# A change to a kernel

A Trainium2 kernel in Tile for eight cores. Each change is traced through the code before it is run; then its result is given, and at the end why.

## The inputs

From the reference program:

~~~python
D_MODEL = 1024
BATCH = 1
SEQ = 256
DEPTH = 2
HEAD_DIM = 64
FOX_HEADS = 8
SB_HEADS = 8
DIFF_HEADS = 4
DIFF_VDIM = 2 * HEAD_DIM
FOX_WIDTH = FOX_HEADS * HEAD_DIM
SB_WIDTH = SB_HEADS * HEAD_DIM
DIFF_QK_WIDTH = DIFF_HEADS * 2 * HEAD_DIM
DIFF_V_WIDTH = DIFF_HEADS * DIFF_VDIM
BRANCH_WIDTH = 512
N_BRANCHES = 3
Q_BLOCK = 128
FFN_DIM = 3584
N_EXPERTS = 8
TOP_K = 2
RMS_EPS = 1e-6
ALIBI_MAX_BIAS = 8.0
N_DENSE = (DEPTH + 1) // 2
N_MOE = DEPTH // 2
SPLIT_SIZES = (FOX_WIDTH, FOX_WIDTH, FOX_WIDTH, FOX_HEADS,
               SB_WIDTH, SB_WIDTH, SB_WIDTH,
               DIFF_QK_WIDTH, DIFF_QK_WIDTH, DIFF_V_WIDTH,
               N_BRANCHES * D_MODEL)
IN_DIM = sum(SPLIT_SIZES)
kernel_name = 'hybrid_fox_stickbreak_diffattn_moe_block'
_drawn_inputs = setup_float32
def setup_float32(seed: int = 0) -> dict:
    key = jax.random.key(0)
    ks = jax.random.split(key, 20)
    f32 = jnp.float32
    def nrm(k, shape, s):
        return jax.random.normal(k, shape, f32) * s
    return {
        'x': nrm(ks[0], (BATCH, SEQ, D_MODEL), 1.0),
        'c': nrm(ks[1], (BATCH, D_MODEL), 1.0),
        'w_ada': nrm(ks[2], (DEPTH, 2, D_MODEL, 3 * D_MODEL), D_MODEL ** -0.5),
        'b_ada': nrm(ks[3], (DEPTH, 2, 3 * D_MODEL), 0.01),
        'norm_g': 1.0 + nrm(ks[4], (DEPTH, 4, D_MODEL), 0.02),
        'w_in': nrm(ks[5], (DEPTH, D_MODEL, IN_DIM), D_MODEL ** -0.5),
        'fox_f_bias': 2.0 + nrm(ks[6], (DEPTH, FOX_HEADS), 0.5),
        'diff_lambda': nrm(ks[7], (DEPTH, 4, HEAD_DIM), 0.1),
        'diff_subln_g': 1.0 + nrm(ks[8], (DEPTH, DIFF_VDIM), 0.02),
        'w_branch': nrm(ks[9], (DEPTH, N_BRANCHES, BRANCH_WIDTH, D_MODEL), BRANCH_WIDTH ** -0.5),
        'w_out': nrm(ks[10], (DEPTH, D_MODEL, D_MODEL), D_MODEL ** -0.5),
        'ffn_w_gate': nrm(ks[11], (N_DENSE, D_MODEL, FFN_DIM), D_MODEL ** -0.5),
        'ffn_w_up': nrm(ks[12], (N_DENSE, D_MODEL, FFN_DIM), D_MODEL ** -0.5),
        'ffn_w_down': nrm(ks[13], (N_DENSE, FFN_DIM, D_MODEL), FFN_DIM ** -0.5),
        'moe_router': nrm(ks[14], (N_MOE, D_MODEL, N_EXPERTS), D_MODEL ** -0.5),
        'moe_w_gate': nrm(ks[15], (N_MOE, N_EXPERTS, D_MODEL, FFN_DIM), D_MODEL ** -0.5),
        'moe_w_up': nrm(ks[16], (N_MOE, N_EXPERTS, D_MODEL, FFN_DIM), D_MODEL ** -0.5),
        'moe_w_down': nrm(ks[17], (N_MOE, N_EXPERTS, FFN_DIM, D_MODEL), FFN_DIM ** -0.5),
    }
def setup_float32(seed=0):
    import zlib
    import numpy as np
    out = dict(_drawn_inputs(seed))
    spreads = {}
    factors = {}
    for name, (base, spread) in spreads.items():
        noise = np.random.default_rng([zlib.crc32(name.encode()), seed]).standard_normal(out[name].shape)
        drawn = base * np.exp(spread * noise) if base else spread * noise
        out[name] = __import__('jax').numpy.asarray(drawn.astype(out[name].dtype))
    for name, factor in factors.items():
        out[name] = (out[name] * factor).astype(out[name].dtype)
    return out
def setup_inputs():
    return {k: jnp.asarray(v).astype(jnp.bfloat16) for k, v in setup_float32(0).items()}
~~~

## The kernel

This version passes the check below. Parts that the changes do not touch are left out, as marked.

~~~python
import math
from concourse import mybir
import concourse.bass as bass
from concourse.masks import make_identity
BF = mybir.dt.bfloat16
HF = mybir.dt.float16
F32 = mybir.dt.float32
AF = mybir.ActivationFunctionType
OP = mybir.AluOpType
AX = mybir.AxisListType
C8 = ("core_a", "core_b", "hbm")
G = [list(range(8))]
D = 1024
S = 256
NEG = -60000.0
FT = [0, 128, 256, 320]
I32 = mybir.dt.int32
U32 = mybir.dt.uint32
ET = mybir.EngineType
def input_shard_spec():
    return {
        "w_out": (None, C8, None),
# ... lines 23 to 32 left out
def kernel(tc, ins, outs):
    nc = tc.nc
    out = outs[0]
    pid_sp = nc.sync.partition_id()
    pid_dve = nc.vector.partition_id()
    last = []
    LIMIT = 3.3
    def wload(o, i):
        n = 1
        for d in o.shape:
            n *= d
        cost = 2 * n * (2 if o.shape[-1] < 256 else 1) / 330e3
        ins_ = nc.sync.dma_start(out=o, in_=i)
        tot = cost
        for q in range(len(last) - 1, -1, -1):
            if tot + last[q][1] > LIMIT:
                tc.add_manual_dep(ins_.ins, last[q][0].ins.name,
                                  mybir.DependencyInfo(mybir.DependencyClass.Sync, mybir.DependencyReason.DATA), reason="pace")
                break
            tot += last[q][1]
        last.append((ins_, cost))
        return ins_
    def after(a, b):
        tc.add_manual_dep(a.ins, b.ins.name,
                          mybir.DependencyInfo(mybir.DependencyClass.NoSync, mybir.DependencyReason.DATA), reason="order")
    PE, ACT, DVE = nc.tensor, nc.scalar, nc.vector
    WA, WB = 0, 0
    act = ACT.activation
    def table(f):
        ACT.preload_act_table(f)
    def exp_table():
        ACT.preload_act_table_set("natural_log_exp_and_others")
    with tc.sbuf_pool(name="const", bufs=1) as cp, tc.sbuf_pool(name="wgt", bufs=1) as wp, \
# ... lines 66 to 68 left out
        crow = cp.tile([8, 128], BF, name="crow")
        nc.sync.dma_start(out=crow[:], in_=ins["c"].rearrange("o (k p) -> (o k) p", p=128))
        prow = cp.tile([128, 128], BF, name="prow")
        DVE.memset(prow[:], 0.0)
        ACT.dma_start(out=prow[8:72, :], in_=ins["norm_g"].rearrange("l n (k p) -> (l n k) p", p=128))
        ACT.dma_start(out=prow[72:84, :], in_=ins["b_ada"].rearrange("l h (t p) -> (l h t) p", p=128))
        ACT.dma_start(out=prow[84:86, :], in_=ins["diff_subln_g"][:, :])
        dlam = cp.tile([128, 2, 4, 64], BF, name="dlam")
        ACT.dma_start(out=dlam[:], in_=ins["diff_lambda"].rearrange("l a b -> (l a b)").unsqueeze(0).broadcast_to([128, 512]).rearrange("p (l a b) -> p l a b", l=2, a=4))
        rout = cp.tile([128, 8, 8], BF, name="rout")
        ACT.dma_start(out=rout[:], in_=ins["moe_router"][0].rearrange("(k p) e -> p k e", p=128))
        exp_table()
        x_sb = ap.tile([128, 2, D], BF, name="x_sb", tag="yr")
        for t in range(2):
            wload(x_sb[:, t], ins["x"][0].rearrange("(t p) d -> p t d", p=128)[:, t])
        def slot(nm):
            return wp.tile([128, 12288], BF, name=nm, tag="big", bufs=5)
        wada = {}
        adas = slot("adas")
        def load_ada(l, h):
            t = adas[:, 3072 * (2 * l + h):3072 * (2 * l + h) + 3072].rearrange("p (k f) -> p k f", k=8)
            src = ins["w_ada"][l, h].rearrange("(k p) f -> p k f", p=128)
            for q in range(4):
                wload(t[:, 2 * q:2 * q + 2], src[:, 2 * q:2 * q + 2])
            wada[l, h] = t
        load_ada(0, 0)
        xo = ap.tile([32, D], BF, name="xo", tag="at")
        nc.sync.dma_start(out=xo[:], in_=ins["x"][0, bass.ds(pid_sp * 32, 32), :])
        fb = cp.tile([128, 2], BF, name="fb")
        for l in range(2):
            nc.sync.dma_start(out=fb[:, l:l + 1], in_=ins["fox_f_bias"][l, bass.ds(pid_sp, 1)].unsqueeze(0).broadcast_to([128, 1]))
        identb = cp.tile([128, 128], BF, name="identb")
        make_identity(nc, identb[:])
        ident = cp.tile([128, 128], HF, name="ident")
        make_identity(nc, ident[:])
        def const(name, dt, v, n=128):
            t = cp.tile([128, n], dt, name=name)
            DVE.memset(t[:], v)
            return t
        def sel(t, step, op, fill, base, cm):
            nc.gpsimd.affine_select(out=t[:], in_=t[:], pattern=[[step, t.shape[-1]]], compare_op=op, fill=fill, base=base, channel_multiplier=cm)
        eps = const("eps", F32, 1e-6, 1)
        ones = const("ones", HF, 1.0)
        twos = const("twos", BF, 2.0)
# ... lines 113 to 118 left out
        big = ap.tile([128, 384], F32, name="big", tag="gm")
        DVE.memset(big[:], 0.0)
        sgs = [ap.tile([128, 256], BF, name=f"sgs{i}") for i in range(2)]
        ats = [ap.tile([128, 256], BF, name=f"ats{i}") for i in range(5)]
# ... lines 123 to 126 left out
        sl = ap.tile([128, 4, 256], F32, name="sl", tag="oe")
# ... lines 128 to 133 left out
        iota = cp.tile([128, 512], HF, name="iota")
        nc.gpsimd.iota(iota[:], pattern=[[1, 512]], base=1, channel_multiplier=0, allow_small_or_imprecise_dtypes=True)
        iota8 = cp.tile([128, 8], F32, name="iota8")
        nc.gpsimd.iota(iota8[:], pattern=[[1, 8]], base=0, channel_multiplier=0, allow_small_or_imprecise_dtypes=True)
        def warm(n, w=512):
            if n:
                t = pp.tile([128, 512], F32, name="warm", tag="bank0")
                for _ in range(n):
                    PE.matmul(t[:, 0:w], ident[:], iotaz[:, 0:w], start=True, stop=True)
        W = {}
        def load_mixer(l):
            wi = ins["w_in"][l].rearrange("(k p) f -> p k f", p=128)
            hdp = pid_sp // 2
            sl_ = slot(f"mix{l}")
            o = [0]
            def part(n, k):
                o[0] += n
                return sl_[:, o[0] - n:o[0]].rearrange("p (k f) -> p k f", k=k)
            t2 = part(3072, 8)
            t1 = part(3072, 8)
            t3 = part(3072, 8)
            tb = part(1024, 8)
            tb2 = part(512, 4)
            to = part(1024, 1)[:, 0, :]
            tf = part(8, 8)
            wload(tf, wi[:, :, bass.ds(pid_sp + 1536, 1)])
            def dpart(j, b):
                for q in range(2):
                    wload(t2[:, 4 * q:4 * q + 4, 128 * j:128 * j + 128], wi[:, 4 * q:4 * q + 4, bass.ds(hdp * 128 + b, 128)])
            def hpart(j, b):
                wload(t1[:, :, 64 * j:64 * j + 64], wi[:, :, bass.ds(pid_sp * 64 + b, 64)])
            dpart(0, 3080)
            dpart(1, 3592)
            for j, b in enumerate([0, 1544, 512, 2056]):
                hpart(j, b)
            dpart(2, 4104)
            hpart(4, 1024)
            hpart(5, 2568)
            for j in range(3):
                for q in range(2):
                    wload(t3[:, 4 * q:4 * q + 4, 128 * j:128 * j + 128], wi[:, 4 * q:4 * q + 4, bass.ds(pid_sp * 128 + 4616 + 1024 * j, 128)])
            wload(tb[0:64], ins["w_branch"][l, 0].rearrange("(r p) f -> p r f", p=64))
            wload(tb[64:128], ins["w_branch"][l, 1].rearrange("(r p) f -> p r f", p=64))
            wload(tb2, ins["w_branch"][l, 2].rearrange("(r p) f -> p r f", p=128))
            wload(to, ins["w_out"][l])
            W[l] = (t1, t2, tf, t3, tb, tb2, to)
        def load_ffn(gsrc, usrc, dsrc, nm, clear=False):
            sl_ = slot(f"ffn{nm}")
            t = sl_[:, 0:7168].rearrange("p (k j f) -> p k j f", k=8, j=2)
            g = gsrc.rearrange("(k p) f -> p k f", p=128)
            u = usrc.rearrange("(k p) f -> p k f", p=128)
            for q in range(4):
                wload(t[:, 2 * q:2 * q + 2, 0, :], g[:, 2 * q:2 * q + 2, :])
                wload(t[:, 2 * q:2 * q + 2, 1, :], u[:, 2 * q:2 * q + 2, :])
            d = sl_[:, 7168:7168 + 4096].rearrange("p (k f) -> p k f", k=4)
            if clear:
                DVE.memset(d[0:64, 3, :], 0.0)
            ds_ = dsrc[0:384].rearrange("(k p) f -> p k f", p=128)
            for q in range(3):
                wload(d[:, q:q + 1, :], ds_[:, q:q + 1, :])
            wload(d[64:128, 3, :], dsrc[384:448, :])
            return t, d
        load_mixer(0)
        for (l, h) in [(0, 1), (1, 0), (1, 1)]:
            load_ada(l, h)
        pc_ = pp.tile([128, 1024], BF, name="ppar", tag="bank5")
        PE.transpose(pc_[:, 0:8], crow[:], identb[0:8, 0:8])
        c_sb = cp.tile([128, 8], F32, name="c_sb")
        DVE.tensor_copy(c_sb[:], pc_[:, 0:8])
        cs = cp.tile([128, 8], F32, name="cs")
# ... lines 204 to 207 left out
        csil = cp.tile([128, 8, 2], BF, name="csil")
        DVE.tensor_copy(csil[:, :, 0], cs[:])
        DVE.tensor_tensor(csil[:, :, 1], cs[:], csil[:, :, 0], op=OP.subtract)
        ppar2 = pp.tile([128, 1024], BF, name="ppar2", tag="bank6")
        PE.transpose(ppar2[:, 0:128], prow[:], identb[:])
        par = cp.tile([128, 128], F32, name="par")
# ... lines 214 to 217 left out
        identf = cp.tile([8, 8], F32, name="identf")
        DVE.tensor_copy(identf[:], ident[0:8, 0:8])
        iotaz = cp.tile([128, 512], BF, name="iotaz")
        DVE.memset(iotaz[:], 0.0)
        def ada_mm(ps, i, l, h):
            w = wada[l, h]
            for t in range(3):
                for k in range(8):
                    PE.matmul(ps[:, 6 * i + 2 * t:6 * i + 2 * t + 2], w[:, k, 128 * t:128 * t + 128], csil[:, k, :], start=(k == 0), stop=(k == 7))
        def gather(dst, src, pattern, **kw):
            with tc.collective(replica_groups=G, shared_outs=[dst], sems=1) as cc:
                (r,) = cc.sems
                n = cc.remote_dma_broadcast_einops(dst, src, remote_sem=r, **{kw.get("kind", "repeat"): pattern})
                cc.wait_inc(r, n, acquire=[dst])
        mods = {}
        ss = cp.tile([128, 2], F32, name="ss")
        rs0 = cp.tile([128, 2], F32, name="rs0")
        junk = ap.tile([128, D], F32, name="junk", tag="P")
        xh = ap.tile([128, 2, D], HF, name="xh", tag="yb")
# ... lines 237 to 241 left out
        psa = pp.tile([128, 512], F32, name="ada00", tag="bank7")
        ada_mm(psa, 0, 0, 0)
        ar = cp.tile([128, 3], F32, name="adar00")
        DVE.tensor_reduce(ar[:], psa[:, 0:6].rearrange("p (t a) -> p t a", a=2), axis=AX.X, op=OP.add)
        m0 = cp.tile([128, 3], F32, name="m0")
        DVE.tensor_tensor(m0[:], ar[:], bada[:, 0, :], op=OP.add)
        M0 = cp.tile([128, 24], F32, name="M0")
        gather(M0[:].rearrange("p (r t) -> p r t", t=3), m0[:], "R p t -> S p R t")
        mods[0, 0] = M0[:]
        pxt = [pp.tile([128, 4, 256], HF, name=f"xt{k}", tag=f"bank{k}") for k in range(2)]
# ... lines 252 to 254 left out
        half = DVE.snap(pid_dve % 2)
# ... lines 256 to 258 left out
        mb = cp.tile([128, 256], HF, name="mb")
        DVE.tensor_tensor(mb[:], big[:, bass.ds(128 - half * 128, 256)], sl[:].rearrange("p a b -> p (a b)")[:, bass.ds(hd * 256, 256)], op=OP.add)
        def prep(l, h):
            m = mods[l, h]
            A = cp.tile([128, 8], F32, name=f"A{l}{h}")
            DVE.tensor_scalar_add(A[:], m[:, 8:16], 1.0)
            DVE.tensor_tensor(A[:], A[:], gall[:, l, 2 * h, :], op=OP.mult)
            GG = cp.tile([128, 8], F32, name=f"GG{l}{h}")
            DVE.tensor_tensor(GG[:], m[:, 16:24], gall[:, l, 2 * h + 1, :], op=OP.mult)
            return A, m[:, 0:8], GG
        mp = {(0, 0): prep(0, 0)}
        nlam = cp.tile([128, 2], F32, name="nlam")
        for l in range(2):
            lam_init = 0.8 - 0.6 * math.exp(-0.3 * l)
            pr = sp.tile([128, 2, 64], F32, name="pr")
            dv = dlam[:, l].rearrange("p (a b) f -> p a b f", b=2)
            DVE.tensor_tensor(pr[:], dv[:, :, 0, :], dv[:, :, 1, :], op=OP.mult)
            s2 = sp.tile([128, 2], F32, name="s2")
            DVE.tensor_reduce(s2[:], pr[:], axis=AX.X, op=OP.add)
            act(s2[:], s2[:], AF.Exp)
            DVE.tensor_tensor(nlam[:, l:l + 1], s2[:, 1:2], s2[:, 0:1], op=OP.subtract)
            DVE.tensor_scalar_add(nlam[:, l:l + 1], nlam[:, l:l + 1], -lam_init)
        hT = ap.tile([128, 8, S], HF, name="hT0", tag="hev", bufs=2)
        A, B, _ = mp[0, 0]
# ... lines 283 to 288 left out
        nfb = cp.tile([128, 2], F32, name="nfb")
        DVE.tensor_scalar_mul(nfb[:], fb[:], -1.0)
        xT = cp.tile([128, 8, 32], F32, name="xT")
        sxx = cp.tile([128, 32], F32, name="sxx")
        msm = cp.tile([128, 3, 3], F32, name="msm")
        M3 = cp.tile([128, 3, 24], F32, name="M3")
        rout32 = cp.tile([128, 8, 8], F32, name="rout32")
        def small_setup():
            pt = pp.tile([128, 1024], BF, name="xot", tag="bank6")
            for k in range(8):
                PE.transpose(pt[:, 32 * k:32 * k + 32], xo[:, 128 * k:128 * k + 128], identb[0:32, 0:32])
            DVE.tensor_copy(xT[:].rearrange("p k t -> p (k t)"), pt[:, 0:256])
            own_squares()
            DVE.tensor_copy(rout32[:], rout[:])
        def own_squares():
            sq = sp.tile([128, 8, 32], BF, name="sqx")
            act(sq[:], xT[:], AF.Square)
            st = pp.tile([128, 512], F32, name="stx", tag="bank7")
            for k in range(8):
                PE.matmul(st[:, 0:32], ones[:], sq[:, k, :], start=(k == 0), stop=(k == 7))
            DVE.tensor_copy(sxx[:], st[:, 0:32])
        def later_mods():
            ps = pp.tile([128, 512], F32, name="adas", tag="bank7")
            for i, (l, h) in enumerate([(0, 1), (1, 0), (1, 1)]):
                ada_mm(ps, i, l, h)
            r = cp.tile([128, 9], F32, name="adarr")
            DVE.tensor_reduce(r[:], ps[:, 0:18].rearrange("p (t a) -> p t a", a=2), axis=AX.X, op=OP.add)
            DVE.tensor_tensor(msm[:].rearrange("p a t -> p (a t)"), r[:], bada[:, 1:4, :].rearrange("p a t -> p (a t)"), op=OP.add)
            MM = cp.tile([128, 8, 9], F32, name="MM")
            gather(MM[:], msm[:].rearrange("p a t -> p (a t)"), "R p t -> S p R t")
            return MM
        def later_prep(MM):
            DVE.tensor_copy(M3[:].rearrange("p a (r t) -> p a r t", t=3), MM[:].rearrange("p r (a t) -> p a r t", t=3))
            for i, (l, h) in enumerate([(0, 1), (1, 0), (1, 1)]):
                mods[l, h] = M3[:, i, :]
                mp[l, h] = prep(l, h)
        def bk(v):
            return v.unsqueeze(2).broadcast_to([128, 8, 32])
        def bt(v):
            return v.unsqueeze(1).broadcast_to([128, 8, 32])
        def rsqrt_ms(o, i):
            act(o, i, AF.Ln, scale=1.0 / D, bias=eps[:])
            act(o, o, AF.Exp, scale=-0.5)
        def chain(yps, l, h, nxt, MM=None, warms=(0, 0)):
            y3 = yps.rearrange("p (k t) -> p k t", t=32)
            sqy = sp.tile([128, 8, 32], BF, name="sqy")
            act(sqy[:], y3, AF.Square)
            yg = sp.tile([128, 8, 32], F32, name="yg")
            DVE.tensor_tensor(yg[:], y3, bk(mp[l, h][2][:]), op=OP.mult)
            st = pp.tile([128, 512], F32, name="st", tag="bank7")
            for k in range(8):
                PE.matmul(st[:, 0:32], ones[:], sqy[:, k, :], start=(k == 0), stop=(k == 7))
            r = sp.tile([128, 32], F32, name="rstd")
            if nxt is not None:
                xy = sp.tile([128, 8, 32], BF, name="xy")
                DVE.tensor_tensor(xy[:], xT[:], yg[:], op=OP.mult)
                sgg = sp.tile([128, 8, 32], BF, name="sgg")
                act(sgg[:], yg[:], AF.Square)
                for k in range(8):
                    PE.matmul(st[:, 32:64], ones[:], sgg[:, k, :], start=(k == 0), stop=(k == 7))
                for k in range(8):
                    PE.matmul(st[:, 64:96], twos[:], xy[:, k, :], start=(k == 0), stop=(k == 7))
            rsqrt_ms(r[:], st[:, 0:32])
            if nxt is None:
                DVE.tensor_tensor(yg[:], yg[:], bt(r[:]), op=OP.mult)
                DVE.tensor_tensor(xT[:], xT[:], yg[:], op=OP.add)
                return
            early = MM is None
            xa = sp.tile([128, 8, 32], F32, name="xa")
            ya_ = sp.tile([128, 8, 32], F32, name="yga")
            if early:
                A, B, _ = mp[nxt]
                DVE.tensor_tensor(xa[:], xT[:], bk(A[:]), op=OP.mult)
                DVE.tensor_tensor(ya_[:], yg[:], bk(A[:]), op=OP.mult)
            q = sp.tile([128, 32], F32, name="qs")
            DVE.tensor_tensor(q[:], st[:, 32:64], r[:], op=OP.mult)
            DVE.tensor_tensor(q[:], q[:], st[:, 64:96], op=OP.add)
            DVE.tensor_tensor(q[:], q[:], r[:], op=OP.mult)
            DVE.tensor_tensor(q[:], q[:], sxx[:], op=OP.add)
            r2 = sp.tile([128, 32], F32, name="rstd2")
            rsqrt_ms(r2[:], q[:])
# ... lines 370 to 372 left out
            else:
# ... lines 374 to 376 left out
                A, B, _ = mp[nxt]
                DVE.tensor_tensor(xa[:], xT[:], bk(A[:]), op=OP.mult)
            DVE.tensor_tensor(xa[:], xa[:], bt(r2[:]), op=OP.mult)
            hm = sp.tile([128, 8, 32], HF, name="hm")
            DVE.tensor_tensor(hm[:], xa[:], bk(B), op=OP.add)
            ev = ap.tile([128, 8, S], HF, name="hev", tag="hev", bufs=2)
            gather(ev[:].rearrange("p k (r t) -> p k r t", t=32), hm[:], "R p k t -> S p k R t")
            lga = None
            if nxt == (1, 1):
                hm32 = sp.tile([128, 8, 32], F32, name="hm32", tag="yga")
                DVE.tensor_tensor(hm32[:], xa[:], bk(B), op=OP.add)
                pl = pp.tile([128, 512], F32, name="pl", tag="bank3")
                for k in range(8):
                    PE.matmul(pl[0:8, 0:32], rout32[:, k, :], hm32[:, k, :], start=(k == 0), stop=(k == 7))
                lgo = sp.tile([8, 32], F32, name="lgo")
                DVE.tensor_copy(lgo[:], pl[0:8, 0:32])
                lga = sp.tile([8, 8, 32], F32, name="lga")
                gather(lga[:], lgo[:], "R p t -> S p R t")
            if early:
                DVE.tensor_tensor(yg[:], yg[:], bt(r[:]), op=OP.mult)
                DVE.tensor_tensor(xT[:], xT[:], yg[:], op=OP.add)
            if nxt != (1, 1):
                own_squares()
            warm(warms[1])
            return ev, lga
        def reduce_y(yacc, between=None, warms=0):
            yb = ap.tile([128, 8, 8, 32], HF, name="yb")
            for i in range(4):
                eng = DVE.tensor_copy if i % 2 == 0 else ACT.copy
                eng(yb[:].rearrange("p s k t -> p k s t")[:, 2 * i:2 * i + 2], yacc[i][:].rearrange("p (k s t) -> p k s t", k=2, t=32))
            yr = ap.tile([128, 8, 256], HF, name="yr")
            gather(yr[:], yb[:].rearrange("p s k t -> p s (k t)"), "R p S f -> S p R f", kind="rearrange")
            res = between() if between is not None else None
            warm(warms)
            py = pp.tile([128, 512], F32, name="pyr", tag="bank6")
            for r in range(8):
                PE.matmul(py[:, 0:256], ident[:], yr[:, r, :], start=(r == 0), stop=(r == 7))
            return py[:, 0:256], res
        def accs():
            return [pp.tile([128, 512], F32, name=f"yacc{i}", tag=f"bank{2 + i}") for i in range(4)]
        pid_pe = PE.partition_id()
        half_pe = PE.snap(pid_pe % 2)
        def mixer(l, hT, fill=None):
            t1, t2, tf, t3, tb, tb2, to = W[l]
            lam_init = 0.8 - 0.6 * math.exp(-0.3 * l)
            def bank(b, name, dt=F32):
                return pp.tile([128, 512 if dt == F32 else 1024], dt, name=name, tag=f"bank{b}")
            def acc(o, lhs, rhs):
                for k in range(8):
                    PE.matmul(o, lhs(k), rhs(k), start=(k == 0), stop=(k == 7))
            def mm(o, a, b, start=False, stop=False):
                PE.matmul(o, a, b, start=start, stop=stop, skip_group_check=True)
            def hk(k):
                return hT[:, k, :]
            pf = bank(7, "pf")
            for t in range(2):
                acc(pf[:, t:t + 1], lambda k: hT[:, k, 128 * t:128 * t + 128], lambda k: tf[:, k, :])
            pd = bank(2, "pd")
            acc(pd[:, 0:128], lambda k: t2[:, k, 0:128], lambda k: hT[:, k, bass.ds(half_pe * 128, 128)])
            f1 = sp.tile([128, 2], F32, name="f1")
            DVE.tensor_scalar(f1[:], pf[:, 0:2], -1.0, nfb[:, l:l + 1], op0=OP.mult, op1=OP.add)
            f2 = sp.tile([128, 2], F32, name="f2")
            act(f2[:], f1[:], AF.Abs)
            act(f2[:], f2[:], AF.Exp, scale=-1.0)
            act(f2[:], f2[:], AF.Ln, bias=1.0)
            sf = sp.tile([128, 2], F32, name="sf")
            DVE.scalar_tensor_tensor(sf[:], f1[:], 0.0, f2[:], op0=OP.max, op1=OP.add)
            sfh = sp.tile([128, 2, 2], HF, name="sfh")
            DVE.tensor_copy(sfh[:, 0, :], sf[:])
            DVE.tensor_tensor(sfh[:, 1, :], sf[:], sfh[:, 0, :], op=OP.subtract)
            nsf = sp.tile([128, 4, 128], HF, name="nsf")
            DVE.tensor_copy(nsf[:], sfh[:].rearrange("p a t -> p (a t)").unsqueeze(2).broadcast_to([128, 4, 128]))
            dq = sp.tile([128, 128], HF, name="dq")
            DVE.tensor_scalar_mul(dq[:], pd[:, 0:128], 0.125)
            acc(pd[:, 256:512], lambda k: t2[:, k, 128:256], hk)
            dk = sp.tile([128, 256], HF, name="dk")
            ACT.copy(dk[:], pd[:, 256:512])
            pq = bank(0, "pq")
            acc(pq[:, 0:256], lambda k: t1[:, k, 0:128], hk)
            qT = sp.tile([128, 256], HF, name="qT")
# ... lines 457 to 462 left out
            mx = sp.tile([128, 4], F32, name="mx")
            sm = sp.tile([128, 4], F32, name="sm")
            rc = sp.tile([128, 4], F32, name="rc")
            pde = sp.tile([128, 2, 256], HF, name="pde")
# ... lines 467 to 469 left out
            kT = sp.tile([128, 256], HF, name="kT")
# ... lines 471 to 477 left out
            dgd = sp.tile([128, 2, 128], HF, name="dgd")
# ... lines 479 to 495 left out
            az = sp.tile([128, 384], F32, name="az")
# ... lines 497 to 508 left out
            vd = sp.tile([128, 2, 128], HF, name="vd")
            DVE.tensor_copy(vd[:].rearrange("p a b -> p (a b)"), pv[:, 0:256])
            eTd = sp.tile([128, 256], HF, name="eTd")
            DVE.tensor_copy(eTd[:], pTd[:, 0:256])
            acc(pvs[:, 128:256], lambda k: hT[:, k, 128:256], lambda k: t1[:, k, 256:384])
            spz = sp.tile([128, 384], F32, name="spz")
            DVE.scalar_tensor_tensor(spz[:], pz[:, 0:384], 0.0, az[:], op0=OP.max, op1=OP.add)
            pe = sp.tile([128, 384], HF, name="pe")
# ... lines 517 to 524 left out
            vs = sp.tile([128, 2, 128], HF, name="vs")
            ACT.copy(vs[:].rearrange("p a b -> p (a b)"), pvs[:, 0:256])
            DVE.reciprocal(rc[:, 0:2], sm[:, 0:2])
            dgf = sp.tile([128, 2, 128], HF, name="dgf")
            for j in range(2):
                DVE.tensor_scalar_mul(dgf[:, j, :], ident[:], rc[:, j:j + 1])
            dsq = sp.tile([128, 128], F32, name="dsq")
            dss = sp.tile([128, 1], F32, name="dss")
# ... lines 533 to 539 left out
            ae = sp.tile([128, 384], HF, name="ae")
            act(ae[:], pz[:, 0:384], AF.Exp)
            table(AF.Sigmoid)
            eT = sp.tile([128, 384], HF, name="eT")
            DVE.tensor_copy(eT[:], pTf[:, 0:384])
            odn = sp.tile([128, 128], HF, name="odn")
# ... lines 546 to 553 left out
            od = sp.tile([128, 128], HF, name="od")
            DVE.tensor_scalar(od[:], pot[:, 0:128], subgf[:, l:l + 1], 1.0 - lam_init, op0=OP.mult, op1=OP.mult)
            oex = ap.tile([128, 3072], HF, name="oex", tag="oe")
            oed = oex[:, 0:1024].rearrange("p (r f) -> p r f", r=8)
            oe = oex[:, 1024:3072].rearrange("p (r f) -> p r f", r=8)
            gather(oed, od[:], "R p f -> S p R f")
            osl = sp.tile([128, 256], HF, name="osl")
            DVE.tensor_copy(osl[:], po[:, 0:256])
            gather(oe, osl[:], "R p f -> S p R f")
            pgA = bank(0, "pgA")
            pgB = bank(7, "pgB")
            gm = ap.tile([128, 1536], F32, name="gm", tag="gm")
# ... lines 566 to 586 left out
            mb_ = sp.tile([128, 256], HF, name="mgb")
# ... lines 588 to 593 left out
        ya = mixer(0, hT, small_setup)
        load_mixer(1)
        moew = [load_ffn(ins["moe_w_gate"][0, e], ins["moe_w_up"][0, e], ins["moe_w_down"][0, e], f"m{e}", clear=e == 0) for e in range(8)]
        py, MM = reduce_y(ya, later_mods)
        hh, _ = chain(py, 0, 0, (0, 1), MM, warms=(0, WB))
        table(AF.Silu)
        ya = accs()
        at = ap.tile([128, 4, S], HF, name="at", tag="at")
        wt, wd = ffnw
        def fdown(f):
            p0 = 64 if f == 3 else 0
            for j in range(8):
                PE.matmul(ya[j // 2][:, 256 * (j % 2):256 * (j % 2) + 256], wd[p0:128, f, 128 * j:128 * j + 128], at[p0:128, f, :],
                          start=(f == 0 and j % 2 == 0), stop=(f == 3), skip_group_check=True)
        for f in range(4):
            pg = pp.tile([128, 512], F32, name="pgu", tag=f"bank{f % 2}")
# ... lines 610 to 612 left out
            sg = sp.tile([128, 256], F32, name="sg", bufs=2)
# ... lines 614 to 618 left out
        exp_table()
        py, _ = reduce_y(ya, warms=WA)
        hT, _ = chain(py, 0, 1, (1, 0), warms=(0, WB))
        ya = mixer(1, hT)
        py, _ = reduce_y(ya, warms=WA)
        hh, lga = chain(py, 1, 0, (1, 1), warms=(0, WB))
        gu = [pp.tile([128, 512], F32, name=f"gu{i}", tag=f"bank{i}") for i in range(2)]
        for i in range(2):
            DVE.memset(gu[i][:], 0.0)
        for e in range(1, 5):
            nc.gpsimd.memset(moew[e][1][0:64, 3, :], 0.0)
        hTok = ap.tile([128, 2, D], HF, name="hTok", tag="yr")
        for t in range(2):
            ptk = pp.tile([128, 1024], HF, name="ptk", tag=f"bank{6 + t}")
# ... lines 633 to 636 left out
        prt = pp.tile([128, 512], F32, name="prt", tag="bank2")
# ... lines 638 to 640 left out
        lg = sp.tile([128, 2, 8], F32, name="lg")
        DVE.tensor_copy(lg[:].rearrange("p a b -> p (a b)"), prt[:, 0:16])
        m8 = sp.tile([128, 2, 8], F32, name="m8")
        mi = sp.tile([128, 2, 8], U32, name="mi")
# ... lines 645 to 647 left out
        z2 = sp.tile([128, 2], F32, name="z2")
# ... lines 649 to 651 left out
        mf = sp.tile([128, 2, 2], F32, name="mf")
        DVE.tensor_copy(mf[:], mi[:, :, 0:2])
        iob = iota8[:].unsqueeze(1).broadcast_to([128, 2, 8])
        isk = [sp.tile([128, 2, 8], HF, name=f"is{a}") for a in range(2)]
        for a in range(2):
            DVE.tensor_tensor(isk[a][:], iob, mf[:, :, a:a + 1].broadcast_to([128, 2, 8]), op=OP.is_equal)
        mk = sp.tile([128, 2, 8], HF, name="mk")
        DVE.tensor_tensor(mk[:], isk[0][:], isk[1][:], op=OP.add)
        pos = pp.tile([128, 512], F32, name="pos", tag="bank3")
# ... lines 661 to 665 left out
        ci = sp.tile([1, 8], I32, name="ci")
        DVE.tensor_scalar_max(ci[:], pos[0:1, 16:24], 1.0)
        slot1 = sp.tile([128, 2, 8], F32, name="slot1")
# ... lines 669 to 673 left out
        P = ap.tile([128, 8, 2, 256], BF, name="P", tag="P")
        def onehot(e):
            for t in range(2):
                DVE.tensor_scalar(P[:, e, t, :], iota[:, 0:256], slot1[:, t, e:e + 1], None, op0=OP.is_equal)
        onehot(0)
        _, cnt[ET.DVE] = nc.values_load_multi_w_load_instructions(ci[0:1, :], engines=[ET.DVE], min_val=1, max_val=256, skip_runtime_bounds_check_because=why)
        def shapes(e):
            c = cnt[ET.PE][e]
            PE.move_shape([PE.shape_register(e)], [[(1, c)]])
            c = cnt[ET.Activation][e]
            ACT.move_shape([ACT.shape_register(e), ACT.shape_register(8 + e)], [[(1, c)], [(1, c), (256, 2)]])
            c = cnt[ET.DVE][e]
            DVE.move_shape([DVE.shape_register(e)], [[(1, c), (256, 2)]])
        def dmm(e, o, w, r, **k):
            g = PE.shape_register(e)
            PE.matmul(o.shape_from_register(g), w, r.shape_from_register(g), skip_group_check=True, **k)
        hTg = {}
        def gather_e(e, h_):
            if h_ == 0:
                shapes(e)
                hTg[e] = ap.tile([128, 8, 256], BF, name="hTg", tag="hTg", bufs=2)
            for q in range(2):
                gp = pp.tile([128, 512], F32, name="gp", tag=f"bank{6 + q}")
# ... lines 697 to 711 left out
        w12 = sp.tile([128, 2, 2], F32, name="w12")
        wd_ = sp.tile([128, 2], F32, name="wden")
# ... lines 714 to 716 left out
        ca = sp.tile([128, 16], F32, name="ca")
        cb = sp.tile([128, 16], F32, name="cbb")
# ... lines 719 to 724 left out
        oi = sp.tile([1, 8], I32, name="oi")
        DVE.tensor_scalar_min(oi[:], cb[0:1, 7:15], 512.0)
        _, off = nc.values_load_multi_w_load_instructions(oi[0:1, :], engines=[ET.Activation, ET.DVE], min_val=0, max_val=512, skip_runtime_bounds_check_because="clamped to 512 above")
        pse = sp.tile([128, 2, 8], F32, name="pse")
        DVE.scalar_tensor_tensor(pse[:], pos[:, 0:16].rearrange("p (a b) -> p a b", a=2), 1.0, cb[:, 7:15].unsqueeze(1).broadcast_to([128, 2, 8]), op0=OP.add, op1=OP.add)
        ps12 = sp.tile([128, 2, 2], F32, name="ps12")
        for a in range(2):
            pm = sp.tile([128, 2, 8], F32, name="pm")
# ... lines 733 to 735 left out
        Cmb = ap.tile([128, 4, 256], HF, name="Cmb", tag="hev", bufs=2)
        pcx = []
        def combine_cols(t):
            if t == 0:
                pcx.append(ap.tile([128, 2, 2, 512], HF, name="pc", tag="yb"))
            pc = pcx[0][:, t]
            for a in range(2):
                DVE.tensor_scalar(pc[:, a, :], iota[:], ps12[:, a, t:t + 1], w12[:, a, t:t + 1], op0=OP.is_equal, op1=OP.mult)
            DVE.tensor_tensor(pc[:, 0, :], pc[:, 0, :], pc[:, 1, :], op=OP.add)
        def combine_rows():
            pcs = pp.tile([128, 1024], HF, name="pcs", tag="bank6")
            for t in range(2):
                for s_ in range(4):
                    PE.transpose(pcs[:, 256 * s_ + 128 * t:256 * s_ + 128 * t + 128], pcx[0][:, t, 0, 128 * s_:128 * s_ + 128], ident[:])
            ACT.copy(Cmb[:].rearrange("p a b -> p (a b)"), pcs[:])
        yT = [ap.tile([128, 4, 768], HF, name=f"yT{i}", tag=["oe", "gm"][i]) for i in range(2)]
        ya = accs()
        def gateup(e, f):
            i = (4 * e + f) % 2
            for j in range(2):
                for k in range(8):
                    dmm(e, gu[i][:, 256 * j:256 * j + 256], moew[e][0][:, k, j, FT[f]:FT[f] + 128], hTg[e][:, k, :], start=(k == 0), stop=(k == 7))
            g = ACT.shape_register(e)
            act(sgs[i][:].shape_from_register(g), gu[i][:, 0:256].shape_from_register(g), AF.Silu)
            p0 = 64 if f == 3 else 0
            o = ats[3 + e % 2] if f == 3 else ats[f]
            DVE.tensor_tensor(o[p0:128, :], sgs[i][p0:128, :], gu[i][p0:128, 256:512], op=OP.mult)
        def down(e, f):
            r = ats[3 + e % 2] if f == 3 else ats[f]
            for j in range(8):
                dmm(e, ya[j // 2][:, 256 * (j % 2):256 * (j % 2) + 256], moew[e][1][:, f, 128 * j:128 * j + 128], r[:],
                    start=(f == 0 and j % 2 == 0), stop=(f == 3))
            if f == 3:
                for q in range(4):
                    o = yT[q // 2][:, 2 * (q % 2):2 * (q % 2) + 2, bass.ds(off[e], 256)]
                    (DVE.tensor_copy if q < 2 else nc.scalar.copy)(o, ya[q][:].rearrange("p (a b) -> p a b", a=2))
        for q in range(4):
            ACT.copy(ya[q][:], iotaz[:])
        for i in range(32):
# ... lines 775 to 784 left out
            if i in (8, 12, 16):
                nc.gpsimd.memset(moew[5 + i // 4 - 2][1][0:64, 3, :], 0.0)
# ... lines 787 to 790 left out
        ya = accs()
        yS = ap.tile([128, 4, D], HF, name="yS", tag="P")
        def slots_to_rows(s_):
            pt = pp.tile([128, 1024], HF, name="yst", tag=f"bank{[0, 1, 6, 7][s_]}")
            for j in range(8):
                PE.transpose(pt[:, 128 * j:128 * j + 128], yT[j // 4][:, j % 4, 128 * s_:128 * s_ + 128], ident[:])
            for q in range(2):
                (DVE.tensor_copy if q == 0 else ACT.copy)(yS[:, s_, 512 * q:512 * q + 512], pt[:, 512 * q:512 * q + 512])
        def to_tokens(s_):
            for j in range(8):
                PE.matmul(ya[j // 2][:, 256 * (j % 2):256 * (j % 2) + 256], yS[:, s_, 128 * j:128 * j + 128], Cmb[:, s_, :],
                          start=(s_ == 0 and j % 2 == 0), stop=(s_ == 3), skip_group_check=True)
        for s_ in range(3):
# ... lines 804 to 806 left out
        for s_ in range(1, 4):
            to_tokens(s_)
        exp_table()
        py, _ = reduce_y(ya, warms=WA)
        chain(py, 1, 1, None)
        xb = sp.tile([128, 8, 32], BF, name="xb")
        DVE.tensor_copy(xb[:], xT[:])
        po = pp.tile([128, 1024], BF, name="pout", tag="bank0")
# ... lines 815 to 817 left out
        ob = sp.tile([128, 256], BF, name="ob")
        DVE.tensor_copy(ob[:], po[:, 0:256])
        oall = ap.tile([128, 8, 256], BF, name="oall", tag="hev", bufs=2)
# ... lines 821 to 825 left out
~~~

## The check

Each version is built for the chip and then run in the instruction-level simulator with its race detector on. The run must end, and the outputs must be finite and agree with the reference within bounds. A version can fail by a data race, a semaphore race, a deadlock, NaN or inf, wrong values, a read of memory that it has not written, or a refusal by the build. The simulator fills memory that was never written with NaN and refuses most reads of bytes that still belong to an earlier tile. Tile gives a tile its slot at its first write; tiles of one tag take their slots in the order in which the code first writes them, while other ready work may be reordered; a deadlock over slots is found when the kernel is built.

## Change 1, to the kernel above

~~~diff
--- before.py
+++ after.py
@@ -56,7 +56,7 @@
         tc.add_manual_dep(a.ins, b.ins.name,
                           mybir.DependencyInfo(mybir.DependencyClass.NoSync, mybir.DependencyReason.DATA), reason="order")
     PE, ACT, DVE = nc.tensor, nc.scalar, nc.vector
-    WA, WB = 0, 0
+    WA, WB, WC = 8, 10, 4
     act = ACT.activation
     def table(f):
         ACT.preload_act_table(f)
@@ -70,13 +70,8 @@
         nc.sync.dma_start(out=crow[:], in_=ins["c"].rearrange("o (k p) -> (o k) p", p=128))
         prow = cp.tile([128, 128], BF, name="prow")
         DVE.memset(prow[:], 0.0)
-        ACT.dma_start(out=prow[8:72, :], in_=ins["norm_g"].rearrange("l n (k p) -> (l n k) p", p=128))
-        ACT.dma_start(out=prow[72:84, :], in_=ins["b_ada"].rearrange("l h (t p) -> (l h t) p", p=128))
-        ACT.dma_start(out=prow[84:86, :], in_=ins["diff_subln_g"][:, :])
         dlam = cp.tile([128, 2, 4, 64], BF, name="dlam")
-        ACT.dma_start(out=dlam[:], in_=ins["diff_lambda"].rearrange("l a b -> (l a b)").unsqueeze(0).broadcast_to([128, 512]).rearrange("p (l a b) -> p l a b", l=2, a=4))
         rout = cp.tile([128, 8, 8], BF, name="rout")
-        ACT.dma_start(out=rout[:], in_=ins["moe_router"][0].rearrange("(k p) e -> p k e", p=128))
         exp_table()
         x_sb = ap.tile([128, 2, D], BF, name="x_sb", tag="yr")
         for t in range(2):
@@ -92,8 +87,10 @@
                 wload(t[:, 2 * q:2 * q + 2], src[:, 2 * q:2 * q + 2])
             wada[l, h] = t
         load_ada(0, 0)
+        nc.sync.dma_start(out=prow[8:72, :], in_=ins["norm_g"].rearrange("l n (k p) -> (l n k) p", p=128))
+        nc.sync.dma_start(out=prow[72:84, :], in_=ins["b_ada"].rearrange("l h (t p) -> (l h t) p", p=128))
+        nc.sync.dma_start(out=prow[84:86, :], in_=ins["diff_subln_g"][:, :])
         xo = ap.tile([32, D], BF, name="xo", tag="at")
-        nc.sync.dma_start(out=xo[:], in_=ins["x"][0, bass.ds(pid_sp * 32, 32), :])
         fb = cp.tile([128, 2], BF, name="fb")
         for l in range(2):
             nc.sync.dma_start(out=fb[:, l:l + 1], in_=ins["fox_f_bias"][l, bass.ds(pid_sp, 1)].unsqueeze(0).broadcast_to([128, 1]))
@@ -187,13 +184,14 @@
                 wload(t[:, 2 * q:2 * q + 2, 1, :], u[:, 2 * q:2 * q + 2, :])
             d = sl_[:, 7168:7168 + 4096].rearrange("p (k f) -> p k f", k=4)
             if clear:
-                DVE.memset(d[0:64, 3, :], 0.0)
+                nc.gpsimd.memset(d[0:64, 3, :], 0.0)
             ds_ = dsrc[0:384].rearrange("(k p) f -> p k f", p=128)
             for q in range(3):
                 wload(d[:, q:q + 1, :], ds_[:, q:q + 1, :])
             wload(d[64:128, 3, :], dsrc[384:448, :])
             return t, d
         load_mixer(0)
+        nc.sync.dma_start(out=xo[:], in_=ins["x"][0, bass.ds(pid_sp * 32, 32), :])
         for (l, h) in [(0, 1), (1, 0), (1, 1)]:
             load_ada(l, h)
         pc_ = pp.tile([128, 1024], BF, name="ppar", tag="bank5")
@@ -224,11 +222,15 @@
             for t in range(3):
                 for k in range(8):
                     PE.matmul(ps[:, 6 * i + 2 * t:6 * i + 2 * t + 2], w[:, k, 128 * t:128 * t + 128], csil[:, k, :], start=(k == 0), stop=(k == 7))
-        def gather(dst, src, pattern, **kw):
-            with tc.collective(replica_groups=G, shared_outs=[dst], sems=1) as cc:
-                (r,) = cc.sems
-                n = cc.remote_dma_broadcast_einops(dst, src, remote_sem=r, **{kw.get("kind", "repeat"): pattern})
-                cc.wait_inc(r, n, acquire=[dst])
+        def exchange(*parts):
+            dsts = [p[0] for p in parts]
+            with tc.collective(replica_groups=G, shared_outs=dsts, sems=len(parts)) as cc:
+                sems = list(cc.sems)
+                inc = [cc.remote_dma_broadcast_einops(d, s_, remote_sem=r, **{kind: pat}) for (d, s_, kind, pat), r in zip(parts, sems)]
+                for d, r, n in zip(dsts, sems, inc):
+                    cc.wait_inc(r, n, acquire=[d])
+        def gather(dst, src, pattern):
+            exchange((dst, src, "repeat", pattern))
         mods = {}
         ss = cp.tile([128, 2], F32, name="ss")
         rs0 = cp.tile([128, 2], F32, name="rs0")
@@ -268,16 +270,6 @@
             return A, m[:, 0:8], GG
         mp = {(0, 0): prep(0, 0)}
         nlam = cp.tile([128, 2], F32, name="nlam")
-        for l in range(2):
-            lam_init = 0.8 - 0.6 * math.exp(-0.3 * l)
-            pr = sp.tile([128, 2, 64], F32, name="pr")
-            dv = dlam[:, l].rearrange("p (a b) f -> p a b f", b=2)
-            DVE.tensor_tensor(pr[:], dv[:, :, 0, :], dv[:, :, 1, :], op=OP.mult)
-            s2 = sp.tile([128, 2], F32, name="s2")
-            DVE.tensor_reduce(s2[:], pr[:], axis=AX.X, op=OP.add)
-            act(s2[:], s2[:], AF.Exp)
-            DVE.tensor_tensor(nlam[:, l:l + 1], s2[:, 1:2], s2[:, 0:1], op=OP.subtract)
-            DVE.tensor_scalar_add(nlam[:, l:l + 1], nlam[:, l:l + 1], -lam_init)
         hT = ap.tile([128, 8, S], HF, name="hT0", tag="hev", bufs=2)
         A, B, _ = mp[0, 0]
         for k in range(8):
@@ -288,6 +280,8 @@
                 act(hT[:, k, :], src, AF.Identity, scale=A[:, k:k + 1], bias=B[:, k:k + 1])
         nfb = cp.tile([128, 2], F32, name="nfb")
         DVE.tensor_scalar_mul(nfb[:], fb[:], -1.0)
+        ACT.dma_start(out=dlam[:], in_=ins["diff_lambda"].rearrange("l a b -> (l a b)").unsqueeze(0).broadcast_to([128, 512]).rearrange("p (l a b) -> p l a b", l=2, a=4))
+        ACT.dma_start(out=rout[:], in_=ins["moe_router"][0].rearrange("(k p) e -> p k e", p=128))
         xT = cp.tile([128, 8, 32], F32, name="xT")
         sxx = cp.tile([128, 32], F32, name="sxx")
         msm = cp.tile([128, 3, 3], F32, name="msm")
@@ -315,8 +309,7 @@
             DVE.tensor_reduce(r[:], ps[:, 0:18].rearrange("p (t a) -> p t a", a=2), axis=AX.X, op=OP.add)
             DVE.tensor_tensor(msm[:].rearrange("p a t -> p (a t)"), r[:], bada[:, 1:4, :].rearrange("p a t -> p (a t)"), op=OP.add)
             MM = cp.tile([128, 8, 9], F32, name="MM")
-            gather(MM[:], msm[:].rearrange("p a t -> p (a t)"), "R p t -> S p R t")
-            return MM
+            return MM, (MM[:], msm[:].rearrange("p a t -> p (a t)"), "repeat", "R p t -> S p R t")
         def later_prep(MM):
             DVE.tensor_copy(M3[:].rearrange("p a (r t) -> p a r t", t=3), MM[:].rearrange("p r (a t) -> p a r t", t=3))
             for i, (l, h) in enumerate([(0, 1), (1, 0), (1, 1)]):
@@ -343,13 +336,15 @@
                 xy = sp.tile([128, 8, 32], BF, name="xy")
                 DVE.tensor_tensor(xy[:], xT[:], yg[:], op=OP.mult)
                 sgg = sp.tile([128, 8, 32], BF, name="sgg")
+                rsqrt_ms(r[:], st[:, 0:32])
                 act(sgg[:], yg[:], AF.Square)
+                st2 = pp.tile([128, 512], F32, name="st2", tag="bank1")
                 for k in range(8):
-                    PE.matmul(st[:, 32:64], ones[:], sgg[:, k, :], start=(k == 0), stop=(k == 7))
+                    PE.matmul(st2[:, 32:64], ones[:], sgg[:, k, :], start=(k == 0), stop=(k == 7))
                 for k in range(8):
-                    PE.matmul(st[:, 64:96], twos[:], xy[:, k, :], start=(k == 0), stop=(k == 7))
-            rsqrt_ms(r[:], st[:, 0:32])
+                    PE.matmul(st2[:, 64:96], twos[:], xy[:, k, :], start=(k == 0), stop=(k == 7))
             if nxt is None:
+                rsqrt_ms(r[:], st[:, 0:32])
                 DVE.tensor_tensor(yg[:], yg[:], bt(r[:]), op=OP.mult)
                 DVE.tensor_tensor(xT[:], xT[:], yg[:], op=OP.add)
                 return
@@ -361,8 +356,8 @@
                 DVE.tensor_tensor(xa[:], xT[:], bk(A[:]), op=OP.mult)
                 DVE.tensor_tensor(ya_[:], yg[:], bk(A[:]), op=OP.mult)
             q = sp.tile([128, 32], F32, name="qs")
-            DVE.tensor_tensor(q[:], st[:, 32:64], r[:], op=OP.mult)
-            DVE.tensor_tensor(q[:], q[:], st[:, 64:96], op=OP.add)
+            DVE.tensor_tensor(q[:], st2[:, 32:64], r[:], op=OP.mult)
+            DVE.tensor_tensor(q[:], q[:], st2[:, 64:96], op=OP.add)
             DVE.tensor_tensor(q[:], q[:], r[:], op=OP.mult)
             DVE.tensor_tensor(q[:], q[:], sxx[:], op=OP.add)
             r2 = sp.tile([128, 32], F32, name="rstd2")
@@ -380,7 +375,7 @@
             hm = sp.tile([128, 8, 32], HF, name="hm")
             DVE.tensor_tensor(hm[:], xa[:], bk(B), op=OP.add)
             ev = ap.tile([128, 8, S], HF, name="hev", tag="hev", bufs=2)
-            gather(ev[:].rearrange("p k (r t) -> p k r t", t=32), hm[:], "R p k t -> S p k R t")
+            parts = [(ev[:].rearrange("p k (r t) -> p k r t", t=32), hm[:], "repeat", "R p k t -> S p k R t")]
             lga = None
             if nxt == (1, 1):
                 hm32 = sp.tile([128, 8, 32], F32, name="hm32", tag="yga")
@@ -391,13 +386,15 @@
                 lgo = sp.tile([8, 32], F32, name="lgo")
                 DVE.tensor_copy(lgo[:], pl[0:8, 0:32])
                 lga = sp.tile([8, 8, 32], F32, name="lga")
-                gather(lga[:], lgo[:], "R p t -> S p R t")
+                parts.append((lga[:], lgo[:], "repeat", "R p t -> S p R t"))
+            exchange(*parts)
             if early:
                 DVE.tensor_tensor(yg[:], yg[:], bt(r[:]), op=OP.mult)
                 DVE.tensor_tensor(xT[:], xT[:], yg[:], op=OP.add)
+            warm(warms[1])
             if nxt != (1, 1):
                 own_squares()
-            warm(warms[1])
+                warm(warms[0])
             return ev, lga
         def reduce_y(yacc, between=None, warms=0):
             yb = ap.tile([128, 8, 8, 32], HF, name="yb")
@@ -405,8 +402,12 @@
                 eng = DVE.tensor_copy if i % 2 == 0 else ACT.copy
                 eng(yb[:].rearrange("p s k t -> p k s t")[:, 2 * i:2 * i + 2], yacc[i][:].rearrange("p (k s t) -> p k s t", k=2, t=32))
             yr = ap.tile([128, 8, 256], HF, name="yr")
-            gather(yr[:], yb[:].rearrange("p s k t -> p s (k t)"), "R p S f -> S p R f", kind="rearrange")
-            res = between() if between is not None else None
+            parts = [(yr[:], yb[:].rearrange("p s k t -> p s (k t)"), "rearrange", "R p S f -> S p R f")]
+            res = None
+            if between is not None:
+                res, part = between()
+                parts.append(part)
+            exchange(*parts)
             warm(warms)
             py = pp.tile([128, 512], F32, name="pyr", tag="bank6")
             for r in range(8):
@@ -414,8 +415,17 @@
             return py[:, 0:256], res
         def accs():
             return [pp.tile([128, 512], F32, name=f"yacc{i}", tag=f"bank{2 + i}") for i in range(4)]
-        pid_pe = PE.partition_id()
-        half_pe = PE.snap(pid_pe % 2)
+        def lambdas():
+            for l in range(2):
+                lam_init = 0.8 - 0.6 * math.exp(-0.3 * l)
+                pr = sp.tile([128, 2, 64], F32, name="pr")
+                dv = dlam[:, l].rearrange("p (a b) f -> p a b f", b=2)
+                DVE.tensor_tensor(pr[:], dv[:, :, 0, :], dv[:, :, 1, :], op=OP.mult)
+                s2 = sp.tile([128, 2], F32, name="s2")
+                DVE.tensor_reduce(s2[:], pr[:], axis=AX.X, op=OP.add)
+                act(s2[:], s2[:], AF.Exp)
+                DVE.tensor_tensor(nlam[:, l:l + 1], s2[:, 1:2], s2[:, 0:1], op=OP.subtract)
+                DVE.tensor_scalar_add(nlam[:, l:l + 1], nlam[:, l:l + 1], -lam_init)
         def mixer(l, hT, fill=None):
             t1, t2, tf, t3, tb, tb2, to = W[l]
             lam_init = 0.8 - 0.6 * math.exp(-0.3 * l)
@@ -432,7 +442,7 @@
             for t in range(2):
                 acc(pf[:, t:t + 1], lambda k: hT[:, k, 128 * t:128 * t + 128], lambda k: tf[:, k, :])
             pd = bank(2, "pd")
-            acc(pd[:, 0:128], lambda k: t2[:, k, 0:128], lambda k: hT[:, k, bass.ds(half_pe * 128, 128)])
+            acc(pd[:, 0:256], lambda k: t2[:, k, 0:128], hk)
             f1 = sp.tile([128, 2], F32, name="f1")
             DVE.tensor_scalar(f1[:], pf[:, 0:2], -1.0, nfb[:, l:l + 1], op0=OP.mult, op1=OP.add)
             f2 = sp.tile([128, 2], F32, name="f2")
@@ -446,8 +456,10 @@
             DVE.tensor_tensor(sfh[:, 1, :], sf[:], sfh[:, 0, :], op=OP.subtract)
             nsf = sp.tile([128, 4, 128], HF, name="nsf")
             DVE.tensor_copy(nsf[:], sfh[:].rearrange("p a t -> p (a t)").unsqueeze(2).broadcast_to([128, 4, 128]))
+            if l == 0:
+                lambdas()
             dq = sp.tile([128, 128], HF, name="dq")
-            DVE.tensor_scalar_mul(dq[:], pd[:, 0:128], 0.125)
+            DVE.tensor_scalar_mul(dq[:], pd[:, bass.ds(half * 128, 128)], 0.125)
             acc(pd[:, 256:512], lambda k: t2[:, k, 128:256], hk)
             dk = sp.tile([128, 256], HF, name="dk")
             ACT.copy(dk[:], pd[:, 256:512])
@@ -556,10 +568,9 @@
             oex = ap.tile([128, 3072], HF, name="oex", tag="oe")
             oed = oex[:, 0:1024].rearrange("p (r f) -> p r f", r=8)
             oe = oex[:, 1024:3072].rearrange("p (r f) -> p r f", r=8)
-            gather(oed, od[:], "R p f -> S p R f")
             osl = sp.tile([128, 256], HF, name="osl")
             DVE.tensor_copy(osl[:], po[:, 0:256])
-            gather(oe, osl[:], "R p f -> S p R f")
+            exchange((oed, od[:], "repeat", "R p f -> S p R f"), (oe, osl[:], "repeat", "R p f -> S p R f"))
             pgA = bank(0, "pgA")
             pgB = bank(7, "pgB")
             gm = ap.tile([128, 1536], F32, name="gm", tag="gm")
@@ -594,8 +605,8 @@
         ya = mixer(0, hT, small_setup)
         load_mixer(1)
         moew = [load_ffn(ins["moe_w_gate"][0, e], ins["moe_w_up"][0, e], ins["moe_w_down"][0, e], f"m{e}", clear=e == 0) for e in range(8)]
-        py, MM = reduce_y(ya, later_mods)
-        hh, _ = chain(py, 0, 0, (0, 1), MM, warms=(0, WB))
+        py, MM = reduce_y(ya, later_mods, warms=4)
+        hh, _ = chain(py, 0, 0, (0, 1), MM, warms=(3, WB))
         table(AF.Silu)
         ya = accs()
         at = ap.tile([128, 4, S], HF, name="at", tag="at")
@@ -618,15 +629,17 @@
         fdown(3)
         exp_table()
         py, _ = reduce_y(ya, warms=WA)
-        hT, _ = chain(py, 0, 1, (1, 0), warms=(0, WB))
+        hT, _ = chain(py, 0, 1, (1, 0), warms=(3, WB))
         ya = mixer(1, hT)
         py, _ = reduce_y(ya, warms=WA)
-        hh, lga = chain(py, 1, 0, (1, 1), warms=(0, WB))
+        hh, lga = chain(py, 1, 0, (1, 1), warms=(3, WB))
+        def clear(e):
+            DVE.memset(moew[e][1][0:64, 3, :], 0.0)
         gu = [pp.tile([128, 512], F32, name=f"gu{i}", tag=f"bank{i}") for i in range(2)]
         for i in range(2):
             DVE.memset(gu[i][:], 0.0)
-        for e in range(1, 5):
-            nc.gpsimd.memset(moew[e][1][0:64, 3, :], 0.0)
+        clear(1)
+        warm(WC)
         hTok = ap.tile([128, 2, D], HF, name="hTok", tag="yr")
         for t in range(2):
             ptk = pp.tile([128, 1024], HF, name="ptk", tag=f"bank{6 + t}")
@@ -782,8 +795,8 @@
                 combine_cols(i // 4 - 2)
             if i == 15:
                 combine_rows()
-            if i in (8, 12, 16):
-                nc.gpsimd.memset(moew[5 + i // 4 - 2][1][0:64, 3, :], 0.0)
+            if f == 3 and e + 2 < 8:
+                clear(e + 2)
             if i >= 2:
                 down(*divmod(i - 2, 4))
         down(7, 2)
~~~

### Trace

1. The diff, hunk by hunk.
 - `WA, WB, WC = 8, 10, 4` turns on `warm`, which writes a PSUM tile of tag `bank0`.
 - The `prow` loads move from the ACT queue to sync; the `dlam` and `rout` loads stay on ACT and move after `hT0`; the `xo` load moves after `load_mixer(0)`.
 - The clear in `load_ffn` moves from DVE to gpsimd.
 - `exchange` puts several broadcasts into one collective with one semaphore each; `gather` wraps it.
 - The lambda block becomes `lambdas()`, called in `mixer(0)`.
 - `later_mods` returns a part for `exchange` to send.
 - `chain` gets `st2` (tag `bank1`), an earlier `rsqrt_ms`, one exchange for `ev` and `lga`, and warms.
 - `reduce_y` joins `yr` and `MM`; the mixer joins `oed` and `oe`.
 - `half_pe` goes; `pd[:, 0:256]` is computed whole and DVE picks its half.
 - Expert clears become `clear(e)` on DVE, spread over the loop; `warm(WC)` follows the `gu` memsets.

2. Moved loads. Is any destination read before its load in code order? `prow` is cleared by DVE, then rows 8:86 are loaded, and `PE.transpose(ppar2[:, 0:128], prow[:], ...)` comes later; Tile tracks the write after write across engines. `xo` is first read in `small_setup`, passed to `mixer(0, ...)`, after the new load. The printed tag `at` order stays `xo`, then `at`. `rout` is read in `small_setup`, also after its load. `dlam` is read by `lambdas()`, called inside `mixer(0)`, after its load. These close.

3. `nlam` is now written in `mixer(0)` between `nsf` and `dq`. Both columns are filled there, so layer 1 has its value. The lines that read `nlam` are left out; the printed code before the call does not read it. The operands `s2`, `pr` and `dlam` are SBUF, legal for DVE and ACT.

4. `pd`, bank 2. The first group writes columns 0:256 with `start` at k=0 and finishes at k=7. The second, 256:512, starts afterwards. Its `start` clears the written-bits of the bank but not the data, as the Trainium skill's PSUM page states, and the first group needs no further accumulation. DVE reads `pd[:, bass.ds(half * 128, 128)]`: offset 0 or 128, width 128, inside 0:256. `half` is a DVE snap of `pid_dve % 2`, on the engine that uses it. One PSUM input with an SBUF output is legal. The PE write of 256:512 and the DVE read share a bank, and Tile orders same-bank accesses. Whether omitted lines still name `half_pe` is not printed.

5. `st2`, bank 1. Is it read under the right name? Columns 32:64 and 64:96 are written to `st2`, and both `q` lines read `st2`. `st[:, 0:32]` still feeds `rsqrt_ms`. With `nxt=None`, `r` is computed in that branch and `st2` is never needed. With `nxt` set, `r` is computed before either `q` line. The two `st2` groups are sequential, so the second `start` hurts nothing. Bank 1 tenants around it, such as `pxt[1]`, the later `pgu` and `gu[1]`, are written and read wholly before or wholly after it in code order, so the slot passes on. Part of `chain` is left out and is not guessed at.

6. `exchange`. Could one wait be met by another part's increments? `sems=len(parts)` gives part 0 and part 1 different semaphores; `zip(parts, sems)` sends on them, and the second loop waits with the matching `n` and acquires the matching destination. All sends precede all waits, so no core waits on a peer whose send sits behind its own wait in this block. Every core runs the same sequence. Sources: `yb` and `msm` in `reduce_y`, `hm` and `lgo` in `chain`, `od` and `osl` in the mixer, each written before the call. `oed` and `oe` are columns 0:1024 and 1024:3072 of `oex`: disjoint.

7. Return shapes. `later_mods` returns `(MM, part)`; `reduce_y` unpacks `res, part`, sends both and returns `MM` to `chain`. Without `between`, `res` is None. `gather` lost its keyword, but the only printed caller using `kind=` now uses `exchange`.

8. `warm` operands. `ident` is fp16 and `iotaz` bf16, both initialised before the first warm call. The Trainium skill does not forbid a bf16 and fp16 pair; the code already multiplies `ones` (fp16) by `sqy` (bf16) on PE. The output is fp32, 512 columns, one bank, and is never read. In `reduce_y` and `chain` the bank 0 predecessors (`pgA`, `pgu`, `yst`) have their printed users earlier, and nothing still to come in code needs them.

9. `warm(WC)` comes after `DVE.memset(gu[0])`, and `gu[0]` has tag `bank0`. With eight tags named bank0 to bank7 of one bank each, the eight banks admit one slot per tag. So can the warm tile get its slot? It must wait for the release of `gu[0]`, whose last printed user is the gate-up work at i=30 (e=7, f=2; i=31 uses `gu[1]`). Does that work depend on warm? The matmuls in `gateup` read `moew` and `hTg` and write `gu`; none reads the warm tile. Other ready PE work may pass the unready warm matmuls, so they move behind the expert loop. Next in bank 0 is `yst` for s_=0, which needs `yT` and follows warm. The chain is `gu[0]`, warm, `yst`, with no edge back. The warm-up loses its purpose, but no cycle shows. `gu[0]` is not overwritten, since warm has its own tile.

10. Expert clears. The `big` slots number five; among expert tiles m5 takes over from an earlier one no sooner than that one's release. Assuming `e, f = divmod(i, 4)` in the omitted loop lines, clears run at i=3 (expert 2), 7 (3), 11 (4), 15 (5), 19 (6), 23 (7); expert 1 is cleared before the loop and expert 0 in the load. Readers: `down(e, 3)` runs at i=4e+5: expert 1 at 9, 2 at 13, 5 at 25, 7 at 33 (after the loop). Each clear is earlier in code.

11. Does a clear wait for something behind it? If m5 follows m0, m0's last read is `down(0, 3)` at i=5, before clear 5 at i=15. For m6 after m1, i=9 precedes 19; for m7 after m2, 13 precedes 23. No cycle. The clear covers partitions 0:64 of block 3; the load covers 64:128: disjoint. DVE and gpsimd may both write SBUF. The new `clear` does not disturb `load_ffn`, whose parameter has its own scope.

12. Weighing. Printed lines show no unordered access, no shared semaphore count and no unwritten read. The riskiest new access is the `warm(WC)` tile behind live `gu[0]`; the line that closes it is `dmm(e, gu[i]...)`, which takes nothing from warm, so expert work can proceed first. If that reordering failed, the fault would be a slot deadlock at build. Smaller doubts are the two slices of `oex` in one collective and unseen names. The forecast is a pass.

Verdict before the run: it passes the check (chance of passing: 69 in 100).

### Result

The version deadlocked.

~~~text
concourse.bass_interp.DeadlockException: Deadlock detected!
Tile ffnm5_770 (needed by I-771, InstDMACopy from kernel.py::45) is waiting for a slot of tag 'big' of pool 'wgt' (bufs=5); all of that tag's slots are held by ffnm0_704, ffnm1_718, ffnm2_731, ffnm3_744, ffnm4_757.
Tile warm_1650 (needed by I-1651, InstMatmult from kernel.py::139) is waiting for a slot of tag 'bank0' of pool 'ps' (bufs=1); all of that tag's slots are held by gu0_1645.
If the tiles on a line above must be live at the same time, raise bufs= for their tag or give some of them another tag.
Core 0, ins I-775, InstDMACopy from kernel.py::45 deadlocked waiting for instruction I-771, InstDMACopy from kernel.py::45 to complete in instruction I-775
Core 0, ins I-776, InstDMACopy from kernel.py::45 deadlocked waiting for instruction I-772, InstDMACopy from kernel.py::45 to complete in instruction I-776
Core 0, ins I-784, InstDMACopy from kernel.py::45 deadlocked waiting for instruction I-771, InstDMACopy from kernels/ti
~~~

## Trying a fix

The bank0 line says that warm_1650, needed by matmul I-1651, waits for the one slot held by gu0_1645. Step 9 names this wait but lets expert work pass it. The two gu memsets run, then warm(WC) asks for bank0 while gu[0] is live until gateup at i=30. That work needs m5 to m7. ffnm5_770, needed by I-771, waits for m0 to m4; m0 is free only after down(0, 3) at i=5, behind warm in the code. The run shows that this work did not pass warm. I-775 and I-776 only wait for I-771 and I-772; the rest is cut. The added warm(WC) set it off. It must be written before gu[0] takes bank0; there its last printed predecessor is chain's own finished warm tile.

~~~diff
--- before.py
+++ after.py
@@ -636,9 +636,9 @@
         def clear(e):
             DVE.memset(moew[e][1][0:64, 3, :], 0.0)
+        warm(WC)
         gu = [pp.tile([128, 512], F32, name=f"gu{i}", tag=f"bank{i}") for i in range(2)]
         for i in range(2):
             DVE.memset(gu[i][:], 0.0)
         clear(1)
-        warm(WC)
         hTok = ap.tile([128, 2, D], HF, name="hTok", tag="yr")
         for t in range(2):
~~~

The four warm matmuls now finish with bank0 before the gu[0] memset, so no slot request stands between gu[0] and its last gate-up. Expert 0 can then release m0 for m5. The patch adds no tile and no bytes. The other warm calls follow finished bank0 tiles. A second fault could still show, in the joined exchanges, st2 in bank1 or the spread clears, and left-out lines keep some doubt, but a pass is likely. Chance of passing: 85 in 100.

The patched version passed the check.

The patched version passed, so `warm(WC)` ahead of `gu` ends the deadlock; it was not run on a chip. The patch cures the fault for the check, giving up only the place after the memsets and `clear(1)`. "no slot request stands between gu[0] and its last gate-up" is too wide: `big`, `hTg` and `bank6` or `bank7` requests stand there; none printed is for `bank0`. What kept PE work behind is not in the printed lines.

## Why change 1 failed

Tiles of one tag get their slots in the order in which the code first writes them, and under a single-slot tag the next tile waits until the live one is released. The check's text states the order. Reordering is open only to ready work, and nothing there promises that the releasing work gets past the blocked matmul. Before the change `WA` and `WB` were 0, so `warm` allocated nothing, and no printed `warm` call stood between the `gu` memsets and the expert loop.

On a chip. The build stops while the instructions are being ordered, so no program exists and nothing reaches a chip.

The trace in hindsight. Step 9 found the place and then closed it wrongly. It wrote "Other ready PE work may pass the unready warm matmuls, so they move behind the expert loop." That was assumed: permission to reorder ready work is not a promise that it gets past an instruction blocked on a slot. The printed code left the danger open, since all the `gateup` matmuls on the way to the release of `gu[0]` come after the warm matmuls on the same engine, and whether they may pass them is not printed.

For a way back from warm to the loop, step 9 tested only data edges ("none reads the warm tile"), so its "no cycle shows" did not hold. Step 8's "nothing still to come in code needs them" covered the warms in `reduce_y` and `chain`, not this one. Step 11's "No cycle" weighed the `big` tag alone and did not carry in a blocked expert loop. Step 12 repeated the close ("so expert work can proceed first"), named a slot deadlock as the fallback and still forecast a pass. The patched version moved only this call, and it passed.

To carry over. When a change adds a scratch PSUM tile under a single-slot tag, check whether an earlier tile of that tag is still live and is released only through later work that comes behind the new tile's instructions on their engine or depends on them; a missing data dependence does not show that this work will pass the blocked instruction.
